# A change to a kernel

A Trainium2 kernel in raw Bass. Each change is traced through the code before it is run; then its result is given, and at the end why.

## The inputs

From the reference program:

~~~python
D_MODEL = 1024
BATCH = 1
SEQ = 256
DEPTH = 2
BLOCK = 128
EPS = 1e-6
NEG = -1e30
MLA_HEADS = 8
MLA_Q_RANK = 256
MLA_KV_RANK = 128
MLA_NOPE = 64
MLA_ROPE = 32
MLA_V = 64
MLA_WIDTH = MLA_HEADS * MLA_V
ROPE_THETA = 10000.0
SWA_HEADS = 8
SWA_KV_HEADS = 2
SWA_GROUP = SWA_HEADS // SWA_KV_HEADS
SWA_HEAD_DIM = 64
SWA_WINDOW = 128
SWA_WIDTH = SWA_HEADS * SWA_HEAD_DIM
SWA_KV_WIDTH = SWA_KV_HEADS * SWA_HEAD_DIM
DIFF_HEADS = 4
DIFF_HEAD_DIM = 64
DIFF_WIDTH = DIFF_HEADS * 2 * DIFF_HEAD_DIM
REL_BUCKETS = 32
REL_MAX_DIST = 128
REL_HEADS = SWA_HEADS + DIFF_HEADS
N_BRANCH = 3
IN_SPLITS = (MLA_Q_RANK, MLA_KV_RANK, MLA_ROPE, MLA_WIDTH,
             SWA_WIDTH, SWA_KV_WIDTH, SWA_KV_WIDTH, SWA_WIDTH,
             DIFF_WIDTH, DIFF_WIDTH, DIFF_WIDTH, DIFF_WIDTH,
             N_BRANCH * D_MODEL)
IN_COLS = sum(IN_SPLITS)
N_EVEN = (DEPTH + 1) // 2
N_ODD = DEPTH // 2
LRU_WIDTH = D_MODEL // 2
LRU_BLOCKS = 8
LRU_BLOCK = LRU_WIDTH // LRU_BLOCKS
TOP_K = 2
def setup_inputs(seed=0):
    out = dict(first_inputs(seed))
    for name, value in second_inputs(seed + 1).items():
        if name != "x":
            out[name + "_2"] = value
    return out
def setup_inputs(seed=0):
    import zlib
    import numpy as np
    out = dict(_drawn_inputs(seed))
    spreads = {}
    factors = {'g_q': 4.65,
     'sink': 8.0,
     'norm_mix_2': 2.936,
     'norm_ffn_2': 2.77,
     'norm_final_2': 8.11,
     'ev_ga_b_2': 8.0,
     'ev_gx_b_2': 8.0,
     'ev_f_b_2': 15.131,
     'od_gate_b_2': 5.156,
     'od_head_norm_2': 4.667}
    for name, (base, spread) in spreads.items():
        noise = np.random.default_rng([zlib.crc32(name.encode()), seed]).standard_normal(out[name].shape)
        drawn = base * np.exp(spread * noise) if base else spread * noise
        out[name] = __import__('jax').numpy.asarray(drawn.astype(out[name].dtype))
    for name, factor in factors.items():
        out[name] = (out[name] * factor).astype(out[name].dtype)
    return out
~~~

## The kernel

This version passes the check below. Parts that the changes do not touch are left out, as marked.

~~~python
from contextlib import ExitStack
import numpy as np
import concourse.bass as bass
from concourse import mybir
F32 = mybir.dt.float32
F32R = mybir.dt.float32r
I32 = mybir.dt.int32
U32 = mybir.dt.uint32
ALU = mybir.AluOpType
ACT = mybir.ActivationFunctionType
AX_X = mybir.AxisListType.X
P = 128
EPS = 1e-6
NEG = -1e30
HEAD = 64
# ... lines 16 to 18 left out
def shape_constants(S):
# ... lines 20 to 44 left out
    before = (j < i)
# ... lines 46 to 50 left out
    return {name: np.ascontiguousarray(a.astype(np.float32)) for name, a in out.items()}
class Ticks:
    def __init__(self, known):
        self.known, self.counts = known, {}
    def tick(self, sem, *step, by=1):
        self.counts[sem.name] = self.counts.get(sem.name, 0) + by
        self.counts[(sem.name, *step)] = self.counts[sem.name]
        return by
    def when(self, sem, *step):
        return self.known.get((sem.name, *step), 1)
def two_blocks(nc, A, C, out, known):
    _, S, D = A["x"].shape
    L = A["w_in"].shape[0]
    KD, NT = D // P, S // P
    FF = A["ev_ffn_w1_2"].shape[2]
    NE, _, FE = A["od_exp_w1_2"].shape[1:]
    SLOT, RING = 2176, 6
    ticks = Ticks(known)
    tick, when = ticks.tick, ticks.when
    ctx = ExitStack()
    dense = ExitStack()
    def sb(name, *shape, dt=F32, within=ctx):
        t = within.enter_context(nc.sbuf_tensor(name, [P, int(np.prod(shape))], dt))[:, :]
        return split(t, *shape)
    def split(t, *shape):
        if len(shape) == 2:
            return t.rearrange("p (a b) -> p a b", b=shape[1])
        if len(shape) == 3:
            return t.rearrange("p (a b c) -> p a b c", b=shape[1], c=shape[2])
# ... lines 80 to 85 stand in the diff
    EHALF, ERING = KD * BLK // 2, 14
    POOL = EHALF * ERING
    PIECE, PIECES = KD * P, 4
    with ExitStack() as over:
        sb("below_hidden", 4096, within=over)
        hidden_hi, hidden_lo = (sb("hidden_" + n, 4, S, dt=F32R, within=over) for n in ("hi", "lo"))
        sb("below_pieces", 10240, within=over)
        piece_hi, piece_lo = (sb("piece_" + n, PIECES, PIECE, dt=F32R, within=over) for n in ("hi", "lo"))
        left_hi, left_lo = (sb("left_" + n, KD, S, dt=F32R, within=over) for n in ("hi", "lo"))
    pool = ctx.enter_context(nc.sbuf_tensor("pool", [P, POOL], F32))[:, :]
    taken = [0]
    def place(*shape):
        n = int(np.prod(shape))
        t = pool[:, taken[0]:taken[0] + n]
        taken[0] += n
        assert taken[0] <= POOL, taken[0]
        return split(t, *shape)
    expert_ring = pool
    ident = sb("ident", P)
    mean = {n: sb(f"mean{n}", P) for n in (1024, 256, 128)}
# ... lines 106 to 111 stand in the diff
    probs = split(sq_flat, 4, NT, S)
    sq = split(sq_flat, KD, S)
    sbias = sb("sbias", 2 * NT * S, within=dense)
    probsT = sb("probsT", 2, NT, S, within=dense)
    zeros_sb = split(sbias, 2 * NT * S)[:, 0:512]
    sbias = split(sbias, 2, NT, S)
    tmp = sb("tmp", 2, S, within=dense)
    dense.close()
    w_hi = [sb(f"w_hi{i}", EHALF, dt=F32R) for i in range(3)]
    w_lo = [sb(f"w_lo{i}", EHALF, dt=F32R) for i in range(3)]
    xe_hi, xe_lo = sb("xe_hi", KD, P, dt=F32R), sb("xe_lo", KD, P, dt=F32R)
    hT_hi, hT_lo = sb("hT_hi", 4, P, dt=F32R), sb("hT_lo", 4, P, dt=F32R)
# ... lines 124 to 134 stand in the diff
    table_up, lines = split(flat[:, 0:12 * 384], 12, 384), flat[:, 4608:5120]
    flip, onehot_sb, window_sb = flat[:, 5120:5248], flat[0:32, 5248:5760], None
    table = place(12, 384)
    z = {b: place(4, S) for b in "abc"}
    o = {"a": z["a"], "b": z["b"], "c": place(4, S)}
    cq_flat = place(3 * S)
    cq = split(cq_flat, 3, S)
    rowsA, rowsB = cq_flat[:, 0:P], cq_flat[:, P:2 * P]
    krope = place(S)
    qn, qr, kn = place(4, S), place(2, S), place(4, S)
    va = place(NT, 512)
# ... lines 146 to 148 left out
    xin = split(xin, NT, D)
# ... lines 150 to 178 left out
    ERING_FIRST = 8
    assert taken[0] <= (ERING_FIRST - 2) * EHALF
    taken[0] = (ERING_FIRST - 2) * EHALF
    gz, go = place(8, S), place(8, S)
    assert taken[0] <= ERING_FIRST * EHALF
# ... lines 184 to 186 left out
    bank = [ctx.enter_context(nc.psum_tensor(f"bank{i}", [P, 512], F32))[:, :] for i in range(8)]
# ... lines 188 to 191 left out
    for name in ("g_pre", "g_post", "b_ada", "norm_mix_2", "norm_ffn_2"):
        vector_rows(name, A[name].rearrange("l (c p) -> (l c) p", p=P), A[name].shape[0] * A[name].shape[1] // P, rowsA)
    vector_rows("norm_final_2", A["norm_final_2"].rearrange("(c p) -> c p", p=P), KD, rowsA)
    NA = rows[-1][3]
    for name in ("g_q", "g_kv", "g_sub", "ev_conv_b_2", "ev_ga_b_2", "ev_gx_b_2", "ev_lambda_2", "od_gate_b_2",
                 "od_head_norm_2", "c"):
        vector_rows(name, A[name].rearrange("l (c p) -> (l c) p", p=P), A[name].shape[0] * A[name].shape[1] // P, rowsB)
    vector_rows("ev_conv_w_2", A["ev_conv_w_2"].rearrange("l t (c p) -> (l t c) p", p=P), 16, rowsB)
# ... lines 200 to 204 left out
    def few(n):
        cursor[0] += n
        assert cursor[0] <= 512
        return small[:, cursor[0] - n:cursor[0]]
    c_act, c_t = few(8), few(8)
    modsum, mod, gain, gpost = few(24), few(24), few(8), few(8)
    sink = few(L * 8)
    rel_bias_sb = few(12)[0:32, :]
    iota8 = few(8)
    lamv, lamp, lame = split(few(4 * L), 4, L), few(2 * L), few(2 * L)
    nlam, gsub = few(L), few(L)
    mx, nmx, den, rden, esink, scl = (split(few(8), 4, 2) for _ in range(6))
    fb, eps = few(1), few(1)
    halfb, nsp = few(8), few(4)
    lru_s, lru_p = few(4), few(4)
    MAXI = NE + 3
    assert 2 * S < 4 * (P + 1)
# ... lines 222 to 227 stand in the diff
    loaded_gla, loaded_moe = sem("loaded_gla"), sem("loaded_moe")
    x_in = sem("x_in")
    lines_out, table_in = sem("lines_out"), sem("table_in")
    slot_loaded = [sem(f"slot_loaded{i}") for i in range(RING)]
    consts_set, rows_ready = sem("consts_set"), sem("rows_ready")
    psum_ready = sem("psum_ready")
    act_step, dve_step = sem("act_step"), sem("dve_step")
    x_ready, h_ready, sq_ready, rstd_ready = sem("x_ready"), sem("h_ready"), sem("sq_ready"), sem("rstd_ready")
    left_hi_ready, left_ready = sem("left_hi_ready"), sem("left_ready")
    piece_hi_ready, piece_ready = sem("piece_hi_ready"), sem("piece_ready")
# ... lines 238 to 252 left out
    tok_ready, loaded_norm = sem("tok_ready"), sem("loaded_norm")
    pos_ready = sem("pos_ready")
    item_products, item_scalar, item_vector = sem("item_products"), sem("item_scalar"), sem("item_vector")
    expert_loaded = [sem(f"expert_loaded{i}") for i in range(ERING)]
    last_scalar, last_products, last_vector = sem("last_scalar"), sem("last_products"), sem("last_vector")
# ... lines 258 to 261 left out
    def item(key, src, shape=None, copies=None):
# ... lines 263 to 266 left out
        at = (n % RING) * SLOT
        tile = split(ring[:, at:at + int(np.prod(shape))], *shape)
# ... lines 269 to 271 left out
    def cols(name, l, a, b, k=None):
        w = A[name][l]
# ... lines 274 to 277 left out
    for l in range(L):
# ... lines 279 to 286 left out
        for key, a, b in edges:
# ... lines 288 to 294 left out
            elif key == "ckv":
# ... lines 296 to 300 left out
            if key == "za1":
# ... lines 302 to 305 left out
                ukv = A["w_ukv"][l].rearrange("p (h d) -> p h d", d=2 * HEAD)
# ... lines 307 to 329 left out
    for i in range(NF + 1):
# ... lines 331 to 333 left out
        if i > 0:
            item(("f2", i - 1), A["ev_ffn_w2_2"][0][256 * i - 256:256 * i].rearrange("(k p) n -> p k n", p=P))
# ... lines 336 to 362 left out
    def psum(eng, *key):
        eng.wait_ge(psum_ready, when(psum_ready, *key))
        return bank[known.get(("bank", *key), 0)]
# ... lines 366 to 372 left out
    SCALE = {"a": float(HEAD + ROPE) ** -0.5, "b": HEAD ** -0.5, "c": HEAD ** -0.5, "f": HEAD ** -0.5}
    def value_cols(b, i):
        if b == "c":
            return 128, i // 2, 0
        return HEAD, i // 2, HEAD * (i % 2)
    CHUNKS = 4
    NBLK = FE // BLK
    halves = []
    for blk in range(NBLK + 1):
        if blk < NBLK:
            halves += [(1, blk, 0), (1, blk, 1), (3, blk, 0), (3, blk, 1)]
        if blk > 0:
            halves += [(2, blk - 1, 0), (2, blk - 1, 1)]
# ... lines 386 to 396 stand in the diff
            if n + 1 < NBLK and q == nth[1, n + 1, 1] + 2:
                steps += [("hT", n)]
        if q == NH - 1:
            steps += [("xe", 0), ("hT", NBLK - 1)]
        return steps
    def span(sem):
        return when(sem, "end") - when(sem, "begin") if known else 0
    def at(sem, i, *step, items=0):
        return i * span(sem) + (when(sem, *step) + items * span(sem))
    scratch = nc.dram_tensor("scratch", (12, 512), F32, kind="Internal").ap()
    block = ctx.enter_context(nc.Block())
    @block.tensor
    def _(pe):
# ... lines 410 to 412 left out
        def claim(group, key, freed_by, *step):
# ... lines 414 to 417 left out
            busy[n] = (freed_by, when(freed_by, *step))
            ticks.counts[("bank", *key)] = n
            return bank[n]
# ... lines 421 to 426 left out
        def chunk(key, group, freed_by, step, K, left, right, cols=S, rows=P, base=0, fresh=None):
            b = claim(group, key, freed_by, *step)
# ... lines 429 to 434 left out
        def mean_square(key, n, scale, tile=sq, first=0):
            b = claim("gemm", ("ms", *key), rstd_ready, *key)
            for k in range(n):
                pe.wait_ge(sq_ready, when(sq_ready, *key, k))
                m = nc.tensor.matmul(b[:, 0:S], mean[scale], tile[:, first + k], start=(k == 0), stop=(k == n - 1))
# ... lines 440 to 518 left out
        def scores(u):
# ... lines 520 to 525 left out
            elif br == "b":
                pe.wait_ge(proj_ready, when(proj_ready, "kb", l, 0))
            elif br == "c":
# ... lines 529 to 532 left out
            for t in range(NT):
                s = b[:, S * t:S * t + S]
                r = slice(HEAD * (i % 2), HEAD * (i % 2) + HEAD)
                tok = slice(P * t, P * t + P)
                if br == "a":
                    nc.tensor.matmul(s, qn[r, i // 2, tok], kn[r, i // 2], start=True, stop=False)
                    r = slice(ROPE * (i % 4), ROPE * (i % 4) + ROPE)
                    m = nc.tensor.matmul(s, qr[r, i // 4, tok], krope[r, :], start=False, stop=True,
                                         tile_position=(r.start, 0))
                elif br == "b":
                    r = slice(HEAD * (i // 4), HEAD * (i // 4) + HEAD)
                    m = nc.tensor.matmul(s, qb[r, i % 4, tok], kb[r, :], start=True, stop=True)
                elif br == "c":
# ... lines 546 to 560 left out
        def values(u):
# ... lines 562 to 564 left out
            at = {"a": HEAD * i, "b": HEAD * (i // 4), "c": P * (i // 2), "f": HEAD * i}[br]
# ... lines 566 to 569 left out
            elif br == "b":
                pe.wait_ge(proj_ready, when(proj_ready, "vb", l))
            elif br == "c":
# ... lines 573 to 576 left out
            for k in range(NT):
                m = nc.tensor.matmul(b[row:row + width, 0:S], v[:, k, at:at + width], pT[:, k],
# ... lines 579 to 721 left out
        for g in range(2):
            for c in range(4):
# ... lines 724 to 726 left out
                for half in range(2):
                    r = slice(HEAD * half, HEAD * half + HEAD)
# ... lines 729 to 734 left out
        def clear_sums():
            for n in range(4):
                if 4 + n in busy:
                    pe.wait_ge(*busy.pop(4 + n))
                nc.tensor.matmul(bank[4 + n], zeros_sb[:, 0:P], zeros_sb, start=True, stop=False,
                                 skip_group_check=True)
        def down(i, j, last):
            w = take_piece(("f2", i), j)
            n = (2 * i + j) % 4
            for c in range(KD):
                m = product(bank[4 + c // 2][:, S * (c % 2):S * (c % 2) + S], [t[:, P * c:P * c + P] for t in w],
# ... lines 746 to 788 left out
        for hd in range(4):
# ... lines 790 to 796 left out
            for t in range(NT):
                tok = slice(P * t, P * t + P)
# ... lines 799 to 806 left out
                for q in range(2):
# ... lines 808 to 816 left out
                    if n < CHUNKS - 1:
                        r = slice(64 * q, 64 * q + 64)
# ... lines 819 to 855 left out
        m.then_inc(psum_ready, wrote("pos"))
        UP = [(0, 1), (2, 3)]
        Y, TB, FREE = (4, 5), 6, 7
        SC = (2, 3, 6, 7)
        def gather():
            for g, n in enumerate((FREE, 2)):
                for c in range(4):
                    for t in range(NT):
                        m = nc.tensor.matmul(bank[n][:, P * c:P * c + P], h_tok[:, t, P * (4 * g + c):P * (4 * g + c) + P],
                                             pick_tok[:, t], start=(t == 0), stop=(t == NT - 1))
                yield g, m
# ... lines 867 to 874 stand in the diff
        pe.wait_ge(route_ready, when(route_ready, "picked"))
        pe.wait_ge(tok_ready, when(tok_ready, "h", NT - 1, 1))
        for g, m in gather():
            m.then_inc(psum_ready, wrote("gather", g))
        pe.wait_ge(consts_set, when(consts_set, "hid"))
        for n in Y:
            m = nc.tensor.matmul(bank[n], hid[:, 0:P], hid, start=True, stop=True)
        m.then_inc(item_products, tick(item_products, by=max(span(item_products), 1)))
        ticks.counts[("item_products", "begin")] = ticks.counts["item_products"]
        count = pe.value_load(item_count[0:1, 0:1].bitcast(I32), min_val=NE, max_val=MAXI)
        with pe.Fori(0, count) as i:
            def weights(q, a):
                pe.wait_ge(item_vector, at(item_vector, i, "lo", q))
                return [split(w[q % 3], a, EHALF // a) for w in (w_hi, w_lo)]
            def up(blk, w, b):
                for half in range(2):
                    q = nth[w, blk, half]
                    hi, lo = weights(q, 4)
                    for k in range(4):
                        c = 4 * half + k
                        m = product(b, (xe_hi[:, c], xe_lo[:, c]), (hi[:, k], lo[:, k]), c == 0, c == KD - 1)
                    m.then_inc(item_products, tick(item_products, "half", q))
            def turn_hidden(blk):
                pe.wait_ge(item_vector, at(item_vector, i, "hid", blk))
                for c in range(4):
                    m = nc.tensor.transpose(bank[TB][:, P * c:P * c + P], hid[:, P * c:P * c + P], ident)
                m.then_inc(item_products, tick(item_products, "turned", blk))
            def down(blk):
                pe.wait_ge(item_vector, at(item_vector, i, "hT", blk))
                for half in range(2):
                    q = nth[2, blk, half]
                    hi, lo = weights(q, 2)
                    for k in range(2):
                        c = 2 * half + k
                        for n in range(2):
                            col = slice(512 * n, 512 * n + 512)
                            m = product(bank[Y[n]], (hT_hi[:, c], hT_lo[:, c]), (hi[:, k, col], lo[:, k, col]),
                                        blk == 0 and c == 0, blk == NBLK - 1 and c == 3)
                    m.then_inc(item_products, tick(item_products, "half", q))
            pe.wait_ge(item_vector, at(item_vector, i, "xe", items=-1))
            for blk in range(NBLK):
                b1, b3 = UP[blk % 2]
                if blk == 1:
                    pe.wait_ge(item_vector, at(item_vector, i, "add", 0))
                up(blk, 1, bank[b1])
                if blk == 1:
                    pe.wait_ge(item_vector, at(item_vector, i, "add", 2))
                if blk > 0:
# ... lines 923 to 929 stand in the diff
                    pe.wait_ge(item_vector, at(item_vector, i, "add", 3))
                    for t in range(NT):
                        m = nc.tensor.transpose(bank[FREE][:, P * t:P * t + P], gate_tok[:, t], ident)
                    m.then_inc(item_products, tick(item_products, "gateT"))
                if blk > 0:
                    down(blk - 1)
            pe.wait_ge(item_scalar, at(item_scalar, i, "gateT"))
            pe.wait_ge(item_vector, at(item_vector, i, "pick"))
            for g, m in gather():
                m.then_inc(item_products, tick(item_products, "gather", g))
# ... lines 940 to 946 stand in the diff
    def _(act):
        def fetch(s, dst, src, **how):
            act.dma_start(dst, src, **how).then_inc(s, tick(s, by=16))
        for dst, ap, n, end in rows:
            base = end - n if dst is rowsA else end - n - NA
            fetch(loaded_rows, dst[base:base + n, :], ap)
        ticks.counts[("loaded_rows", "all")] = ticks.counts["loaded_rows"]
        fetch(loaded_bias, rel_bias_sb, A["rel_bias"])
        fetch(loaded_bias, onehot_sb, C["onehot"])
        fetch(loaded_bias, window_sb, C["window"])
        for n, name in enumerate(("lam_q1", "lam_k1", "lam_q2", "lam_k2")):
            fetch(loaded_bias, lamv[0:HEAD, n], A[name].rearrange("l d -> d l"),
                  allow_slow_non_contiguous=True)
        ticks.counts[("loaded_bias", "all")] = ticks.counts["loaded_bias"]
        fetch(loaded_tables, sink, A["sink"].rearrange("l h -> (l h)").partition_broadcast(P))
        fetch(loaded_tables, fb[0:8, :], A["ev_f_b_2"].rearrange("l h -> h l"), allow_slow_non_contiguous=True)
# ... lines 963 to 969 left out
        nc.scalar.activation(c_t, vec("c", 0, 8), ACT.Tanh, scale=0.5).then_inc(act_step, tick(act_step, "c"))
        def modulation(l, i):
# ... lines 972 to 974 left out
            nc.scalar.activation(modsum[:, 4 * i:4 * i + 4], b[:, 0:4], ACT.Copy)\
# ... lines 976 to 978 left out
        act.dma_start(scratch, lines[0:12, :]).then_inc(lines_out, tick(lines_out, "all", by=16))
# ... lines 980 to 983 left out
        act.dma_start(table_up, shifted).then_inc(table_in, tick(table_in, "all", by=16))
# ... lines 985 to 990 left out
        def piece_upper(n):
# ... lines 992 to 998 left out
            nc.scalar.activation(piece_tiles(n, *src.shape[1:])[0], src, ACT.Copy)\
                .then_inc(piece_hi_ready, tick(piece_hi_ready, n))
        def left_upper(key, k, src, *ready):
            act.wait_ge(*ready)
            nc.scalar.activation(left_hi[:, k], src, ACT.Copy).then_inc(left_hi_ready, tick(left_hi_ready, *key, k))
# ... lines 1004 to 1007 left out
        def copy_out(key, dst, n=S):
            b = psum(act, *key)
            nc.scalar.activation(dst, b[0:dst.shape[0], 0:n], ACT.Copy).then_inc(proj_ready, tick(proj_ready, *key))
        def half_tanh(key, dst):
            b = psum(act, *key)
            nc.scalar.activation(dst, b[:, 0:S], ACT.Tanh, scale=0.5).then_inc(tanh_ready, tick(tanh_ready, *key))
        def exps(u):
# ... lines 1015 to 1017 left out
            src = bank[known.get(("bank", "s", br, l, i), 0)] if br == "a" else None
            for t in range(NT):
                s = src[:, S * t:S * t + S] if br == "a" else sbias[:, n % 2, t]
                m = nc.scalar.activation(probs[:, n % 4, t], s, ACT.Exp, bias=nmx[:, n % 4, t:t + 1],
                                         scale=SCALE["a"] if br == "a" else 1.0, accum_out=den[:, n % 4, t:t + 1])
# ... lines 1023 to 1027 left out
        def turned_out(u):
# ... lines 1029 to 1033 left out
            nc.scalar.activation(probsT[:, n % 2].rearrange("p a b -> p (a b)"), b, ACT.Copy)\
                .then_inc(probT_ready, tick(probT_ready, br, l, i))
        def squared_out(u):
            br, l, i, _ = u
            if br == "c":
# ... lines 1039 to 1041 left out
                nc.scalar.activation(o["c"][:, i // 2], b[:, 0:S], ACT.Copy)\
# ... lines 1043 to 1056 left out
        for l in range(L):
# ... lines 1058 to 1063 left out
            if l == 0:
                for i in range(12):
                    b = psum(act, "table", i)
                    nc.scalar.activation(table[:, i], b[:, 0:384], ACT.Copy)\
# ... lines 1068 to 1098 left out
            for j in range(2):
                b = psum(act, "vc", l, j)
                nc.scalar.activation(vc[:, :, 256 * j:256 * j + 256], b.rearrange("p (t n) -> p t n", t=NT), ACT.Copy)\
# ... lines 1102 to 1109 left out
            for c in range(KD):
                b = psum(act, "out", l, c)
                nc.scalar.activation(sq[:, c], b[:, 0:S], ACT.Square, scale=0.5)\
                    .then_inc(sq_ready, tick(sq_ready, "post", l, c))
                nc.scalar.activation(yo[:, c], b[:, 0:S], ACT.Copy, scale=0.5)\
# ... lines 1115 to 1127 left out
        for g, name in enumerate(("ev_ga_w_2", "ev_gx_w_2")):
            for half in range(2):
                fetch(loaded_block2, lru_w[HEAD * half:HEAD * half + HEAD, g],
                      A[name][0].rearrange("(c a) i j -> a i c j", a=2)[half])
        ticks.counts[("loaded_block2", "all")] = ticks.counts["loaded_block2"]
        for i, (name, dst) in enumerate((("xr", conv[:, :, 3:3 + S]), ("yr", yr), ("qf", qf), ("kf", kf))):
# ... lines 1134 to 1136 left out
            if name == "xr":
                act.wait_ge(clog_ready, when(clog_ready, "abs"))
                nc.scalar.activation(tmp[0:8, 0], tmp[0:8, 0], ACT.Exp, scale=-1.0)\
                    .then_inc(lru_act, tick(lru_act, "fexp"))
                act.wait_ge(lru_dve, when(lru_dve, "lam_abs"))
                nc.scalar.activation(lru_p, lru_p, ACT.Exp, scale=-1.0).then_inc(lru_act, tick(lru_act, "lam"))
# ... lines 1143 to 1145 left out
        for j in range(2):
            b = psum(act, "vf", j)
            nc.scalar.activation(vf[:, :, 256 * j:256 * j + 256], b.rearrange("p (t n) -> p t n", t=NT), ACT.Copy)\
# ... lines 1149 to 1152 left out
        for g in range(2):
            for c in range(4):
                b = psum(act, "lru", g, c)
                nc.scalar.activation((rg, ig)[g][:, c], b[:, 0:S], ACT.Tanh, scale=0.5,
# ... lines 1157 to 1161 left out
        nc.scalar.activation(conv[:, :, 0:S], conv[:, :, 0:S], ACT.Tanh, scale=float(np.sqrt(2.0 / np.pi)))\
            .then_inc(lru_act, tick(lru_act, "gelu"))
        act.wait_ge(lru_dve, when(lru_dve, "under_root"))
        nc.scalar.activation(ug, ug, ACT.Sqrt, scale=-1.0).then_inc(lru_act, tick(lru_act, "root"))
# ... lines 1166 to 1176 left out
        for p in range(UP, piece_no[("gq",), 0]):
            (name, *i), j = pieces[p]
            if name == "f3":
                n = 2 * i[0] + j
                b = bank[known.get(("bank", "up", i[0], j), 0)]
# ... lines 1182 to 1193 left out
        fetch(loaded_gla, w2lr[0:16, :], A["od_gate_w2_2"][0])
# ... lines 1195 to 1201 left out
        def values_out(j):
            b = psum(act, "gv", j)
            nc.scalar.activation(gv[:, :, 256 * j:256 * j + 256], b.rearrange("p (t n) -> p t n", t=NT), ACT.Copy)\
# ... lines 1205 to 1213 left out
        nc.scalar.activation(kintra, kintra, ACT.Exp, scale=-1.0).then_inc(gla_act, tick(gla_act, "exp"))
        act.wait_ge(gla_dve, when(gla_dve, "one"))
        nc.scalar.activation(kintra, kintra, ACT.Ln).then_inc(gla_act, tick(gla_act, "ln"))
        for hd in range(4):
            act.wait_ge(gla_dve, when(gla_dve, "b", hd))
            nc.scalar.activation(qdec[:, hd], glog[:, hd], ACT.Exp).then_inc(gla_act, tick(gla_act, "eb", hd))
            nc.scalar.activation(kintra[:, hd], glog[:, hd], ACT.Exp, scale=-1.0)\
                .then_inc(gla_act, tick(gla_act, "enb", hd))
            nc.scalar.activation(decay[:, hd], glog[:, hd, 63:256:64], ACT.Exp).then_inc(gla_act, tick(gla_act, "decay", hd))
            for n in range(CHUNKS):
                nc.scalar.activation(kstate[:, hd, 64 * n:64 * n + 64], glog[:, hd, 64 * n:64 * n + 64], ACT.Exp,
                                     scale=-1.0, bias=glog[:, hd, 64 * n + 63:64 * n + 64])\
# ... lines 1226 to 1228 left out
        for hd in range(4):
            b = psum(act, "kst", hd)
            nc.scalar.activation(kstate_t[:, hd].rearrange("p a b -> p (a b)"), b[:, 0:S], ACT.Copy)\
# ... lines 1232 to 1235 left out
            for e in range(2):
# ... lines 1237 to 1239 left out
                nc.scalar.activation(go[:, 2 * hd + e], b[:, 0:S], ACT.Copy).then_inc(gla_act, tick(gla_act, "o", hd, e))
            root("gla", hd, slot=hd)
        squares(("ffn", 1), KD, x, lambda k: (x_ready, when(x_ready, "odout", k)))
        root("ffn", 1)
        act.wait_ge(psum_ready, when(psum_ready, "ms", "ffn", 1))
        fetch(loaded_moe, before, C["before"])
        fetch(loaded_moe, iota, C["iota"])
        ticks.counts[("loaded_moe", "all")] = ticks.counts["loaded_moe"]
        for name, dst in (("h", h_tok), ("x", acc)):
            for t in range(NT):
                for g in range(2):
                    b = psum(act, name + "tok", t, g)
                    nc.scalar.activation(dst[:, t, 512 * g:512 * g + 512], b, ACT.Copy)\
# ... lines 1253 to 1259 stand in the diff
            m = nc.scalar.activation(xe_hi[:, 4 * g:4 * g + 4].rearrange("p a b -> p (a b)"), bank[GB[g]], ACT.Copy)
            if g == 0:
                m.then_inc(route_act, tick(route_act, "xe0"))
        m.then_inc(item_scalar, tick(item_scalar, by=max(span(item_scalar), 1)))
        ticks.counts[("item_scalar", "begin")] = ticks.counts["item_scalar"]
        act.wait_ge(route_ready, when(route_ready, "items"))
        count = act.value_load(item_count[0:1, 0:1].bitcast(I32), min_val=NE, max_val=MAXI)
# ... lines 1267 to 1274 stand in the diff
                act.wait_ge(item_products, at(item_products, i, "half", q - 3) if q >= 3 else
# ... lines 1276 to 1285 stand in the diff
                    elif step == "hT":
                        act.wait_ge(item_products, at(item_products, i, "turned", n))
                        nc.scalar.activation(hT_hi.rearrange("p a b -> p (a b)"), bank[6], ACT.Copy)\
# ... lines 1289 to 1295 stand in the diff
                            act.wait_ge(item_products, at(item_products, i, "gather", g))
# ... lines 1297 to 1302 stand in the diff
            nc.scalar.activation(h_tok[:, t], acc[:, t], ACT.Square, accum_out=ssum[:, t:t + 1])\
                .then_inc(last_scalar, tick(last_scalar, "square", t))
        act.wait_ge(last_scalar, when(last_scalar, "square", NT - 1))
        nc.scalar.activation(ssum, ssum, ACT.Sqrt, scale=1.0 / D, bias=eps).then_inc(last_scalar, tick(last_scalar, "root"))
    @block.vector
    def _(dve):
        V = nc.vector
        def link(m):
            m.then_inc(dve_step, tick(dve_step))
            dve.wait_ge(dve_step, ticks.counts["dve_step"])
        def bank_of(*key):
            return bank[known.get(("bank", *key), 0)]
# ... lines 1315 to 1365 left out
        for l in range(L):
            link(V.tensor_tensor(nlam[:, l:l + 1], lame[:, 2 * l + 1:2 * l + 2], lame[:, 2 * l:2 * l + 1], ALU.subtract))
# ... lines 1368 to 1422 left out
        def output(u):
# ... lines 1424 to 1428 left out
            r = slice(row, row + width)
# ... lines 1430 to 1506 left out
        def piece_lower(n):
# ... lines 1508 to 1511 left out
            hi, lo = piece_tiles(n, *src.shape[1:])
            V.tensor_tensor(lo, src, hi.bitcast(F32), ALU.subtract).then_inc(piece_ready, tick(piece_ready, n))
            freed_at[where[pieces[n][0]]] = (piece_ready, ticks.counts["piece_ready"])
        def left_lower(key, k, src):
            dve.wait_ge(left_hi_ready, when(left_hi_ready, *key, k))
            V.tensor_tensor(left_lo[:, k], src, left_hi[:, k].bitcast(F32), ALU.subtract)\
# ... lines 1518 to 1578 left out
        link(V.scalar_tensor_tensor(tmp[0:8, 1], clog[0:8, 2], 0.0, tmp[0:8, 0], ALU.min, ALU.subtract))
# ... lines 1580 to 1619 left out
        for p in range(UP, piece_no[("gq",), 0]):
            (name, *i), j = pieces[p]
            if name == "f3":
# ... lines 1623 to 1631 left out
                V.tensor_tensor(hidden_lo[:, n % 4], hidden[:, n % 4], hidden_hi[:, n % 4].bitcast(F32), ALU.subtract)\
                    .then_inc(hidden_ready, tick(hidden_ready, "parts", i, j))
            piece_lower(p + PIECES)
        def add_sums(name, *key):
            dve.wait_ge(psum_ready, when(psum_ready, *key))
            for c in range(KD):
                V.tensor_tensor(x[:, c], bank[4 + c // 2][:, S * (c % 2):S * (c % 2) + S], x[:, c], ALU.add)\
# ... lines 1639 to 1649 left out
        link(V.scalar_tensor_tensor(kstate, glog, 0.0, kintra, ALU.min, ALU.subtract))
# ... lines 1651 to 1698 left out
        for t in range(NT):
# ... lines 1700 to 1702 left out
            m = V.tensor_tensor(route[:, 8 + t, 0:1], route[:, 2 + t, 1:2], route[:, 2 + t, 0:1], ALU.subtract)
        m.then_inc(route_ready, tick(route_ready, "diff"))
        dve.wait_ge(route_act, when(route_act, "exp"))
        second_id = few(1)
# ... lines 1707 to 1731 left out
        for t in range(NT):
            link(V.tensor_scalar(gate_tok[:, t], iota, item_pos[:, t, 0:1], item_gate[:, t, 0:1], ALU.is_equal, ALU.mult))
        second, rank, mine, part = route[:, 0], route[:, 1], route[:, 2], route[:, 3]
        V.tensor_scalar(second, b[:, 16:24], float(P), None, ALU.is_gt)\
# ... lines 1736 to 1738 left out
        link(V.tensor_scalar(part[:, 0:1], rank[:, 7:8], float(NE), None, ALU.add))
        link(V.tensor_copy(item_count.bitcast(I32), part[:, 0:1]))
        link(V.tensor_tensor(rank, rank, second, ALU.subtract))
        link(V.tensor_copy(item_expert[:, 0:NE].bitcast(I32), iota8))
        for j in range(MAXI - NE):
            link(V.scalar_tensor_tensor(mine, rank, float(j), second, ALU.is_equal, ALU.mult))
            for t in range(NT):
                link(V.scalar_tensor_tensor(part, item_pos[:, t, 0:NE], float(-P), mine, ALU.add, ALU.mult))
                link(V.tensor_reduce(item_pos[:, t, NE + j:NE + j + 1], part, AX_X, ALU.add))
                link(V.tensor_tensor(part, item_gate[:, t, 0:NE], mine, ALU.mult))
                link(V.tensor_reduce(item_gate[:, t, NE + j:NE + j + 1], part, AX_X, ALU.add))
# ... lines 1750 to 1756 stand in the diff
        for g in range(2):
            dve.wait_ge(*((route_act, when(route_act, "xe0")) if g == 0 else (item_scalar, when(item_scalar, "begin"))))
            m = V.tensor_tensor(xe_lo[:, 4 * g:4 * g + 4].rearrange("p a b -> p (a b)"), bank[GB[g]],
                                xe_hi[:, 4 * g:4 * g + 4].rearrange("p a b -> p (a b)").bitcast(F32), ALU.subtract)
        m.then_inc(item_vector, tick(item_vector, by=max(span(item_vector), 1)))
        ticks.counts[("item_vector", "begin")] = ticks.counts["item_vector"]
        dve.wait_ge(tok_ready, when(tok_ready, "x", NT - 1, 1))
        count = dve.value_load(item_count[0:1, 0:1].bitcast(I32), min_val=NE, max_val=MAXI)
        def add(r, sem):
# ... lines 1766 to 1771 stand in the diff
                V.tensor_tensor(w_lo[q % 3], ring_slot(q),
                                w_hi[q % 3].bitcast(F32), ALU.subtract).then_inc(item_vector, tick(item_vector, "lo", q))
                for step, n in after(q):
                    if step == "add":
                        for r in range(4):
                            dve.wait_ge(item_products, at(item_products, i, "scatter", r))
                            add(r, item_vector)
                    elif step == "hid":
                        dve.wait_ge(item_scalar, at(item_scalar, i, "silu", n))
                        V.tensor_tensor(hid, hid, bank[2 * (n % 2) + 1], ALU.mult)\
                            .then_inc(item_vector, tick(item_vector, "hid", n))
                    elif step == "hT":
                        dve.wait_ge(item_scalar, at(item_scalar, i, "hT", n))
# ... lines 1785 to 1794 stand in the diff
                        m.then_inc(item_vector, tick(item_vector, "pick"))
                    elif step == "xe":
                        for g in range(2):
                            dve.wait_ge(item_scalar, at(item_scalar, i, "xe", g))
                            m = V.tensor_tensor(xe_lo[:, 4 * g:4 * g + 4].rearrange("p a b -> p (a b)"), bank[GB[g]],
                                                xe_hi[:, 4 * g:4 * g + 4].rearrange("p a b -> p (a b)").bitcast(F32),
# ... lines 1801 to 1806 stand in the diff
        dve.wait_ge(last_scalar, when(last_scalar, "root"))
        V.reciprocal(ssum, ssum).then_inc(last_vector, tick(last_vector, "rstd"))
        dve.wait_ge(last_vector, when(last_vector, "rstd"))
        dve.wait_ge(loaded_norm, when(loaded_norm))
        for t in range(NT):
            V.scalar_tensor_tensor(acc[:, t], acc[:, t], ssum[:, t:t + 1], norm_row, ALU.mult, ALU.mult)\
                .then_inc(last_vector, tick(last_vector, "out", t))
    @block.gpsimd
    def _(pool_engine):
        pool_engine.wait_ge(vecs_ready, when(vecs_ready, "c_act"))
        pool_engine.wait_ge(psum_ready, when(psum_ready, "mod", 0, ADA_VECTOR - 1))
        G = nc.gpsimd
        for l in range(1, L):
            for i in range(6):
                if i > 0:
                    pool_engine.wait_ge(psum_ready, when(psum_ready, "mod", l, i - 1))
                for a in range(2):
# ... lines 1824 to 1831 left out
                    for half in (4, 2):
                        pool_engine.wait_ge(ada1_step, ticks.counts["ada1_step"])
                        G.tensor_tensor(ada_product[:, 0:half], ada_product[:, 0:half], ada_product[:, half:2 * half],
# ... lines 1835 to 1839 left out
    def _(sp):
        sp.dma_start(xin, A["x"][0].rearrange("(t p) d -> p t d", p=P)).then_inc(x_in, tick(x_in, "x", by=16))
        sp.dma_start(ident, C["ident"]).then_inc(x_in, tick(x_in, "ident", by=16))
        w13 = {w: A[f"od_exp_w{w}_2"].rearrange("l e (a k p) f -> (l e) a p k f", a=2, p=P) for w in (1, 3)}
        w2 = A["od_exp_w2_2"].rearrange("l e (a k p) n -> (l e) a p k n", k=2, p=P)
        def load(e, q):
            w, blk, half = halves[q]
            dst = ring_slot(q)
            if w == 2:
                src, dst = w2[e, 2 * blk + half], split(dst, 2, D)
            else:
                src, dst = w13[w][e, half][:, :, BLK * blk:BLK * blk + BLK], split(dst, 4, BLK)
            sp.dma_start(dst, src).then_inc(expert_loaded[q % ERING], 16)
        sp.wait_ge(loaded_rows, when(loaded_rows, "all"))
        for n, (_, copies) in enumerate(stream):
            if n >= RING:
                sp.wait_ge(*freed_at[n - RING])
            for tile, src in copies:
                sp.dma_start(tile, src).then_inc(slot_loaded[n % RING], 16)
        sp.wait_ge(psum_ready, when(psum_ready, "ms", "gla", 3))
        for q in range(ERING - 2):
            load(0, q)
        sp.wait_ge(psum_ready, when(psum_ready, "odout", KD - 1))
        for q in range(ERING - 2, ERING):
            load(0, q)
        sp.wait_ge(route_ready, when(route_ready, "items"))
        count = sp.value_load(item_count[0:1, 0:1].bitcast(I32), min_val=NE, max_val=MAXI)
        def expert(i):
            return sp.value_load(item_expert[0:1, bass.ds(i, 1)].bitcast(I32), min_val=0, max_val=NE - 1)
        with sp.Fori(0, count - 1) as i:
            e, following = expert(i), expert(i + 1)
            for q in range(NH):
                sp.wait_ge(item_vector, at(item_vector, i, "lo", q))
                if q + ERING < NH:
                    load(e, q + ERING)
                else:
                    load(following, q + ERING - NH)
        e = expert(count - 1)
# ... lines 1878 to 1883 stand in the diff
        sp.wait_ge(stored, ticks.counts["stored"])
    ctx.close()
    return ticks.counts
_INS = ['x', 'c', 'w_ada', 'b_ada', 'g_pre', 'g_post', 'w_in', 'g_q', 'w_uq', 'g_kv', 'w_ukv', 'sink', 'lam_q1',
        'lam_k1', 'lam_q2', 'lam_k2', 'g_sub', 'w_o_mla', 'w_o_swa', 'w_o_diff', 'w_out', 'rel_bias', 'norm_mix_2',
        'norm_ffn_2', 'norm_final_2', 'ev_w_in_2', 'ev_conv_w_2', 'ev_conv_b_2', 'ev_ga_w_2', 'ev_ga_b_2',
        'ev_gx_w_2', 'ev_gx_b_2', 'ev_lambda_2', 'ev_f_b_2', 'ev_w_out_2', 'ev_ffn_w1_2', 'ev_ffn_w3_2',
        'ev_ffn_w2_2', 'od_w_in_2', 'od_gate_w2_2', 'od_gate_b_2', 'od_head_norm_2', 'od_w_out_2', 'od_router_2',
        'od_exp_w1_2', 'od_exp_w3_2', 'od_exp_w2_2']
def kernel(**inputs):
    import concourse.bacc as bacc
# ... lines 1895 to 1898 left out
    for _ in range(3):
        nc = bacc.Bacc("TRN2", target_bir_lowering=False, num_devices=1)
        A = {n: nc.dram_tensor(f"in_{n}", a.shape, mybir.dt.from_np(a.dtype), kind="ExternalInput").ap()
             for n, a in arrays.items()}
        C = {n: nc.dram_tensor(f"const_{n}", a.shape, F32, kind="ExternalInput").ap() for n, a in constants.items()}
        out = nc.dram_tensor("out", arrays["x"].shape, F32, kind="ExternalOutput").ap()
        known = two_blocks(nc, A, C, out, known)
    feeds = {f"in_{n}": a for n, a in arrays.items()} | {f"const_{n}": a for n, a in constants.items()}
    r = run_bass_kernel_spmd(nc, [feeds], core_ids=[0])
    return r.results[0]["out"]
~~~

## The check

Each version is built for the chip and then run in the instruction-level simulator with its race detector on. The run must end, and the outputs must be finite and agree with the reference within bounds. A version can fail by a data race, a semaphore race, a deadlock, NaN or inf, wrong values, a read of memory that it has not written, or a refusal by the build. The simulator fills memory that was never written with NaN and refuses most reads of bytes that still belong to an earlier tile.

## Change 1, to the kernel above

~~~diff
--- before.py
+++ after.py
@@ -80,6 +80,8 @@
         return t
     def sem(name):
         return ctx.enter_context(nc.semaphore(name))
+    with ExitStack() as under:
+        y_hi, y_lo = (sb("y_" + n, D, dt=F32R, within=under) for n in ("hi", "lo"))
     x = sb("x", KD, S)
     h = sb("h", KD, S)
     BLK = 512
@@ -106,6 +108,9 @@
     vecs = sb("vecs", 192)
     small = sb("small", 512)
     ones_sb = sb("ones", P)
+    with ExitStack() as under:
+        sb("below_slots", 2 * NT * P, within=under)
+        slots = sb("slots", S, dt=F32R, within=under)
     rstd = sb("rstd", 4, S)
     ring = sb("ring", RING * SLOT, within=dense)
     sq_flat = sb("sq", KD * S, within=dense)
@@ -124,11 +129,10 @@
     hid = sb("hid", BLK)
     h_tok = sb("h_tok", NT, D)
     acc = h.rearrange("p a b -> p (a b)").rearrange("p (t d) -> p t d", t=NT)
-    x_flat = x.rearrange("p a b -> p (a b)")
-    norm_row, y_sb = x_flat[:, 0:D], x_flat[:, D:2 * D]
+    norm_row = pool[:, 0:D]
     rstd_flat = rstd.rearrange("p a b -> p (a b)")
     pick_tok, gate_tok = split(rstd_flat[:, 0:NT * P], NT, P), split(rstd_flat[:, NT * P:2 * NT * P], NT, P)
-    gateT = rstd_flat[:, 2 * NT * P:3 * NT * P]
+    gate_sink = rstd_flat[:, 3 * NT * P:4 * NT * P]
     before, iota = mean[256], mean[128]
     flat = place(3 * KD * S)
     gates = split(flat, 24, S)
@@ -222,6 +226,7 @@
     route = split(few(16 * 8), 16, 8)
     item_pos, item_gate = split(few(NT * (MAXI + 1)), NT, MAXI + 1), split(few(NT * (MAXI + 1)), NT, MAXI + 1)
     item_expert, item_count = few(MAXI + 1), few(1)
+    slot_gate = few(1)
     ssum = few(2)
     loaded_rows, loaded_bias, loaded_tables = sem("loaded_rows"), sem("loaded_bias"), sem("loaded_tables")
     loaded_block2 = sem("loaded_block2")
@@ -386,11 +391,12 @@
     NH = len(halves)
     assert NH % 3 == 0 and NH % ERING == 0
     nth = {hf: q for q, hf in enumerate(halves)}
+    NORM_AT = NH - ERING_FIRST
     def ring_slot(q):
         n = (q + ERING_FIRST) % ERING
         return expert_ring[:, EHALF * n:EHALF * n + EHALF]
     def after(q):
-        steps = []
+        steps = [("y", 0)] * (q == 1)
         for n in range(NBLK):
             if q == nth[3, n, 1] + 2:
                 steps += [("add", 0)] * (n == 0) + [("hid", n)] + [("gateT", 0)] * (n == 1) + [("pick", 0)] * (n == 2)
@@ -867,8 +873,10 @@
         def scatter():
             for r, n in enumerate(SC):
                 t, half = divmod(r, 2)
-                yield r, nc.tensor.matmul(bank[n], gateT[:, P * t:P * t + P], y_sb[:, 512 * half:512 * half + 512],
-                                          start=True, stop=True)
+                for part in (y_hi, y_lo):
+                    m = nc.tensor.matmul(bank[n], slots[:, P * t:P * t + P], part[:, 512 * half:512 * half + 512],
+                                         start=part is y_hi, stop=part is y_lo)
+                yield r, m
         for n in range(8):
             if n in busy:
                 pe.wait_ge(*busy[n])
@@ -923,7 +931,7 @@
                     turn_hidden(blk - 1)
                 up(blk, 3, bank[b3])
                 if blk == 0:
-                    pe.wait_ge(item_scalar, at(item_scalar, i, "y"))
+                    pe.wait_ge(item_vector, at(item_vector, i, "y"))
                     for r, m in scatter():
                         m.then_inc(item_products, tick(item_products, "scatter", r))
                 if blk == 1:
@@ -940,7 +948,7 @@
             turn_hidden(NBLK - 1)
             down(NBLK - 1)
         ticks.counts[("item_products", "end")] = ticks.counts["item_products"]
-        pe.wait_ge(last_scalar, when(last_scalar, "y"))
+        pe.wait_ge(last_vector, when(last_vector, "y"))
         for r, m in scatter():
             m.then_inc(last_products, tick(last_products, r))
     @block.scalar
@@ -1253,7 +1261,6 @@
                         .then_inc(tok_ready, tick(tok_ready, name, t, g))
         act.wait_ge(route_ready, when(route_ready, "diff"))
         nc.scalar.activation(route[:, 8:10, 1:2], route[:, 8:10, 0:1], ACT.Exp).then_inc(route_act, tick(route_act, "exp"))
-        act.dma_start(norm_row, A["norm_final_2"].partition_broadcast(P)).then_inc(loaded_norm, tick(loaded_norm, by=16))
         GB = (7, 2)
         for g in range(2):
             psum(act, "gather", g)
@@ -1267,8 +1274,8 @@
         def copy_results(sem, wait, *step):
             act.wait_ge(*wait)
             for n in range(2):
-                m = nc.scalar.activation(y_sb[:, 512 * n:512 * n + 512], bank[4 + n], ACT.Copy)
-            m.then_inc(sem, tick(sem, *step))
+                nc.scalar.activation(y_hi[:, 512 * n:512 * n + 512], bank[4 + n], ACT.Copy, scale=slot_gate)\
+                    .then_inc(sem, tick(sem, *step, n))
         with act.Fori(0, count) as i:
             for q, (w, blk, half) in enumerate(halves):
                 act.wait_ge(expert_loaded[q % ERING], i * (16 * NH // ERING) + 16 * (q // ERING + 1))
@@ -1276,10 +1283,11 @@
                             at(item_products, i, "half", q - 3 + NH, items=-1))
                 nc.scalar.activation(w_hi[q % 3], ring_slot(q), ACT.Copy)\
                     .then_inc(item_scalar, tick(item_scalar, "hi", q))
-                if q == 1:
-                    copy_results(item_scalar, (item_products, at(item_products, i, "half", NH - 1, items=-1)), "y")
                 for step, n in after(q):
-                    if step == "hid":
+                    if step == "y":
+                        act.wait_ge(item_scalar, at(item_scalar, i, "gateT", items=-1))
+                        copy_results(item_scalar, (item_products, at(item_products, i, "half", NH - 1, items=-1)), "y")
+                    elif step == "hid":
                         act.wait_ge(item_products, at(item_products, i, "half", nth[3, n, 1]))
                         nc.scalar.activation(hid, bank[2 * (n % 2)], ACT.Silu)\
                             .then_inc(item_scalar, tick(item_scalar, "silu", n))
@@ -1289,7 +1297,7 @@
                             .then_inc(item_scalar, tick(item_scalar, "hT", n))
                     elif step == "gateT":
                         act.wait_ge(item_products, at(item_products, i, "gateT"))
-                        nc.scalar.activation(gateT, bank[7][:, 0:S], ACT.Copy)\
+                        nc.scalar.activation(gate_sink, bank[7][:, 0:S], ACT.Copy, accum_out=slot_gate)\
                             .then_inc(item_scalar, tick(item_scalar, "gateT"))
                     elif step == "xe":
                         for g in range(2):
@@ -1297,6 +1305,7 @@
                             nc.scalar.activation(xe_hi[:, 4 * g:4 * g + 4].rearrange("p a b -> p (a b)"), bank[GB[g]],
                                                  ACT.Copy).then_inc(item_scalar, tick(item_scalar, "xe", g))
         ticks.counts[("item_scalar", "end")] = ticks.counts["item_scalar"]
+        act.wait_ge(item_scalar, at(item_scalar, count, "gateT", items=-1))
         copy_results(last_scalar, (item_products, at(item_products, count, "half", NH - 1, items=-1)), "y")
         for t in range(NT):
             act.wait_ge(last_vector, when(last_vector, "add", 2 * t + 1))
@@ -1750,7 +1759,8 @@
             link(V.tensor_tensor(part, iota8, mine, ALU.mult))
             link(V.tensor_reduce(second_id, part, AX_X, ALU.add))
             link(V.tensor_copy(item_expert[:, NE + j:NE + j + 1].bitcast(I32), second_id))
-        link(V.memset(gateT, 0.0))
+        link(V.tensor_scalar(slots, gate_tok.rearrange("p a b -> p (a b)"), 2.0, None, ALU.is_gt))
+        link(V.memset(slot_gate, 0.0))
         V.memset(hid, 0.0).then_inc(consts_set, tick(consts_set, "hid"))
         m = V.memset(item_expert[:, MAXI:MAXI + 1].bitcast(I32), 0).then_inc(route_ready, tick(route_ready, "items"))
         GB = (7, 2)
@@ -1766,6 +1776,13 @@
             t, half = divmod(r, 2)
             a = acc[:, t, 512 * half:512 * half + 512]
             V.tensor_tensor(a, bank[(2, 3, 6, 7)[r]], a, ALU.add).then_inc(sem, tick(sem, "add", r))
+        def lower_results(sem, wait):
+            for n in range(2):
+                dve.wait_ge(*wait(n))
+                half = slice(512 * n, 512 * n + 512)
+                m = V.scalar_tensor_tensor(y_lo[:, half], bank[4 + n], slot_gate, y_hi[:, half].bitcast(F32), ALU.mult,
+                                           ALU.subtract)
+            m.then_inc(sem, tick(sem, "y"))
         with dve.Fori(0, count) as i:
             for q, (w, blk, half) in enumerate(halves):
                 dve.wait_ge(item_scalar, at(item_scalar, i, "hi", q))
@@ -1785,10 +1802,14 @@
                         V.tensor_tensor(hT_lo.rearrange("p a b -> p (a b)"), bank[6],
                                         hT_hi.rearrange("p a b -> p (a b)").bitcast(F32), ALU.subtract)\
                             .then_inc(item_vector, tick(item_vector, "hT", n))
+                    elif step == "y":
+                        lower_results(item_vector, lambda n: (item_scalar, at(item_scalar, i, "y", n)))
+                    elif step == "gateT":
+                        dve.wait_ge(item_products, at(item_products, i, "gateT"))
+                        V.tensor_scalar(slots, bank[7][:, 0:S], 0.0, None, ALU.is_gt)
                     elif step == "pick":
                         for t in range(NT):
                             V.tensor_scalar(pick_tok[:, t], iota, item_pos[:, t, bass.ds(i + 1, 1)], None, ALU.is_equal)
-                        dve.wait_ge(item_products, at(item_products, i, "gateT"))
                         for t in range(NT):
                             m = V.tensor_scalar(gate_tok[:, t], iota, item_pos[:, t, bass.ds(i + 1, 1)],
                                                 item_gate[:, t, bass.ds(i + 1, 1)], ALU.is_equal, ALU.mult)
@@ -1801,6 +1822,7 @@
                                                 ALU.subtract)
                         m.then_inc(item_vector, tick(item_vector, "xe"))
         ticks.counts[("item_vector", "end")] = ticks.counts["item_vector"]
+        lower_results(last_vector, lambda n: (last_scalar, when(last_scalar, "y", n)))
         for r in range(4):
             dve.wait_ge(last_products, when(last_products, r))
             add(r, last_vector)
@@ -1878,6 +1900,8 @@
         for q in range(NH - ERING):
             sp.wait_ge(item_vector, at(item_vector, count, "lo", q, items=-1))
             load(e, q + ERING)
+        sp.wait_ge(item_vector, at(item_vector, count, "lo", NORM_AT, items=-1))
+        sp.dma_start(norm_row, A["norm_final_2"].partition_broadcast(P)).then_inc(loaded_norm, tick(loaded_norm, by=16))
         for t in range(NT):
             sp.wait_ge(last_vector, when(last_vector, "out", t))
             sp.dma_start(out[0, P * t:P * t + P, :], acc[:, t]).then_inc(stored, tick(stored, by=16))
~~~

### Trace

1. The hunks, in order.
- `y_hi`, `y_lo`: F32R, D=1024 each, on an `under` stack closed before `x`.
- `slots`: F32R, 256 floats after 512, on a stack closed before `rstd`.
- `norm_row` moves to `pool[:, 0:D]`; `y_sb` and `gateT` go; `gate_sink` is floats 768..1023 of rstd.
- `slot_gate = few(1)`; `NORM_AT = NH - ERING_FIRST`; `after(1)` starts with `("y", 0)`.
- PE `scatter` does two matmuls per bank (2, 3, 6, 7); it waits on `item_vector`/`last_vector` "y".
- ACT: the norm DMA goes; `copy_results` scales by `slot_gate` and ticks per half; "y" becomes a step; "gateT" accumulates into `slot_gate`; a wait precedes the last copy.
- DVE: initial `slots` and `slot_gate`, `lower_results`, steps "y" and "gateT"; "pick" loses its wait.
- SP: norm DMA after "lo" NORM_AT.

2. Addresses. `x` is KD*S = 8*256 = 2048 floats and y_hi+y_lo is 2048, so they cover x exactly. `slots` starts 512 floats past rstd's start, the old place of `gateT`: pick is 0..255, gate 256..511, slots 512..767, sink 768..1023. No overlap. The stacks close, so there is no growth except one float in `small`. The printed `few` calls with L=2, NE=8, MAXI=11 reach about 400 of 512; lines 200 to 204 are left out.

3. Is x dead when y_hi is written? ACT itself copies every "xtok" bank to `acc` after `psum(act, ...)`, so the PE transposes of x finished before ACT reaches the loop. DVE writes y_lo after `dve.wait_ge(tok_ready, when(tok_ready, "x", NT - 1, 1))`. Closed. The old `norm_row` DMA into x is gone too.

4. First trip, i=0. ACT at q=1 waits `at(item_scalar, 0, "gateT", items=-1)`, that is begin+k-span, with begin=span: k, already met by the "begin" increment. It waits `half NH-1` of the previous item, which equals begin of `item_products`, signalled by the zero products into banks 4 and 5. `slot_gate` was memset under `link` before "items" was signalled, and ACT waits on "items". y_hi = 0. DVE waits `(item_scalar, "y", n)`, then y_lo = 0*0 - 0 = 0. `slots` holds `gate_tok > 2.0`; routing weights of a softmax do not exceed 1, so it is all zeros and written. The scatter adds zero.

5. Middle trip. PE runs up(1) q=0,1 and up(3) q=2,3, then waits item_vector "y". Does that wait close a cycle? ACT's q=3 needs only half 0, and "y" at q=1 needs only the previous item's half NH-1, whose inputs came at q=NH-1 of that trip. DVE's "y" needs ACT's "y". No cycle. PE overwrites banks 4 and 5 in `down(0)` at blk 1, after that wait; DVE's "y" rides its second read, and ACT's reads precede it. ACT on bank 5 may overlap DVE on bank 4, which are different banks. Per bank, `wait(n)` orders ACT before DVE.

6. `slot_gate`. ACT writes it by `accum_out` in "gateT" of item i; ACT reads it as a scale at item i+1 after waiting for that tick. DVE reads it after "y". The next write waits on products "gateT", which PE issues after its wait for item_vector "y". Both directions are ordered. ScalarE takes scale as a [128,1] pointer operand and has an accumulator output, as the Trainium skill's ScalarE page says. `accum_out=den[...]` shows the same form in use, without a preceding clear printed.

7. Arithmetic. A slot holds at most one token of an item, so the sum over 256 transposed gates is that token's gate, and `is_gt 0` is its one-hot. Unselected entries have gate 0. Thus slots^T times gate*y equals the old gateT^T times y. y_hi+y_lo splits the scaled result; both matmuls into a bank use start on hi and stop on lo. All operands are F32R, K=128, N=512: one bank. The STT has one PSUM tensor input and one SBUF tensor input, which the PSUM page allows.

8. `slots` lifetime. DVE writes it after products "gateT", which PE signals after that trip's scatter; matmuls complete in program order. PE reads it next after item_vector "y" of the next trip, later on the same DVE queue. Step order: "gateT" is at n=1, "pick" at n=2, so gate_tok is rewritten after DVE's own wait for the transpose. PE's gather into bank 7 waits item_scalar "gateT" and item_vector "pick", the latter after DVE's bank 7 read. Closed.

9. Bank 7 in "gateT": is ACT's read ordered with DVE's? ACT: `act.wait_ge(item_products, ... "gateT")` then reads `bank[7][:, 0:S]`. DVE: the same wait, then reads the same columns. DVE's preceding wait is "silu" 1, which comes before ACT's gateT read; neither waits on the other afterwards. So no semaphore orders these two reads. The PSUM page says ScalarE-read with VectorE-read on one bank and quadrant collides on the chip when simultaneous. Both are reads, so no byte depends on their order. In time, after silu 1 ACT goes to its 256-column copy (about 186+213 ns plus what the accumulator costs). DVE first does the 512-column `hid` multiply, one PSUM operand, at 1x (over 530 ns), and then reads bank 7. If the transpose is done by silu's end, ACT is finished first; if it lands later than the multiply, the two would start together. PE issues the transposes right after up(3, blk 1), whose last half also starts silu, and add 3 was at q=5, so the early case is expected. This stays an open hazard: possible as a bank conflict, not a value race.

10. `norm_row`. Slot 0 of the ring is held by q with (q+8)%14 = 0; NH%14=0, so q=NH-8=NORM_AT is its last holder. SP waits "lo" NORM_AT of item count-1, by which DVE has read the slot and ACT before it. No later load touches slot 0, since the last item loads only up to q=NH-1. DVE waits `loaded_norm` before reading. The issue precedes the output DMAs, and nothing earlier needs it. Closed.

11. Tail. ACT waits gateT of the last item, copies y with last_scalar ticks 1 and 2; DVE waits each, ticks last_vector "y" = 1; PE scatters; DVE adds. ACT's squares wait for "add". Acyclic. `gate_sink` is rewritten by ACT alone, unread.

12. Weighing. Values, waits, lifetimes and aliases hold. The riskiest access is DVE's `V.tensor_scalar(slots, bank[7][:, 0:S], ...)` beside ACT's read of that bank: a read pair, without a write, likely kept apart by the `hid` multiply on DVE. A detector that counts unordered reads of a bank as a conflict would give B; otherwise the version should pass. PE's waits on "gateT" and "pick" close its write side. A pass is forecast, with B as the clear alternative.

Verdict before the run: it passes the check (chance of passing: 62 in 100).

### Result

The version failed with a data race.

~~~text
PsumBankConflict: PSUM bank conflict (core 0): DVE READ(bank7) and the earlier Activation READ(bank7) both use PSUM bank 7, partitions 0-31, and nothing orders them: the earlier instruction is Activation instruction #815 and engine DVE is only synchronized with Activation instructions through #814.
Prior Instruction I-8895 : ACT Activation wait:S[item_products]>=R[Activation_tmp_8892] out=[dt.float32@rstd_set+768:[[1024, 128], [1, 256]], dt.float32@small_set+395:[[512, 128], [1, 1]]] in=[dt.float32@bank7_set:[[512, 128], [1, 256]], 0, 1, 0] func=ActivationFunctionType.Copy  update:S[item_scalar]++1
Current Instruction I-11606 : DVE TensorScalarPtr wait:S[item_products]>=R[DVE_tmp_11603] out=[dt.float32r@slots_set:[[256, 128], [1, 256]]] in=[dt.float32@bank7_set:[[512, 128], [1, 256]], 0] op0=AluOpType.is_gt reverse0=False op1=AluOpType.bypass reverse1=False apply_transpose=False is_tensor_scalar_addr=False is_scalar_tensor_tensor=False is_tensor_tensor_scan=False negate_second_output=False 
~~~

## Trying a fix

Step 9 found this: I-8895 is ACT's `gate_sink` copy, #815, and I-11606 is DVE's `slots` comparison, both reading bank 7, with DVE synchronized only through #814. A repair can order the two reads; DVE can wait for ACT's existing "gateT" tick, which itself follows PE's transposes.

~~~diff
--- before.py
+++ after.py
@@ -1806,5 +1806,5 @@
                         lower_results(item_vector, lambda n: (item_scalar, at(item_scalar, i, "y", n)))
                     elif step == "gateT":
-                        dve.wait_ge(item_products, at(item_products, i, "gateT"))
+                        dve.wait_ge(item_scalar, at(item_scalar, i, "gateT"))
                         V.tensor_scalar(slots, bank[7][:, 0:S], 0.0, None, ALU.is_gt)
                     elif step == "pick":
~~~

ACT ticks `item_scalar` "gateT" when its read of bank 7 completes, after waiting for PE's transposes, so DVE's read follows both. ACT's step needs only PE, and PE needs "add" 3, which DVE signals earlier, so no cycle forms. PE's gather still waits for "pick", after DVE's read. No semaphore total changes. The remaining risk is a second fault in the change that the early stop hid, such as in the final copy or the norm load; the printed waits there look closed. Chance of passing: 88 in 100.

The patched version passed the check.

The pass confirms that one wait on `item_scalar` "gateT" orders the two reads and that no later fault stops the check; the patched version was not run on a chip. It cures the fault. It gives up the overlap of the two bank 7 reads, which had to go; the wait on PE's transposes now reaches DVE through ACT.

## Why change 1 failed

The deciding rule is in the message and agrees with the PSUM page of the Trainium skill: accesses of two engines to one bank and quadrant need an order, two reads included. Before the change DVE also waited on products "gateT", but only to rewrite `gate_tok`; ACT alone read the bank there.

On trn2 the page measures such a read pair as a collision on every execute when the two overlap, mostly with wrong data. The hazard is real; whether these two overlap was not run.

The trace in hindsight. Step 9 found the exact pair and wrote "no semaphore orders these two reads", then set it aside. Its "Both are reads, so no byte depends on their order" does not hold on the chip: by the PSUM page colliding readers mostly get wrong data.

It then leaned on durations: 186+213 ns for ACT's copy against over 530 ns for DVE's multiply. Durations order nothing; the check asks for an order between the two instructions. Step 12 repeated the error with "likely kept apart by the `hid` multiply" and ranked an unordered access below a pass.

Two identical `item_products` "gateT" waits, with no wait of one engine on the other between them and the two reads, were enough to forecast a data race. The trace named no second fault, and the patched version showed none.

To carry over. When a change makes a second engine read a PSUM bank and quadrant that ScalarE or VectorE already reads, look for a chain of waits that orders one read after the other, directly or through a third engine; a common wait on the producing matmul or transpose, or a difference in instruction durations, is not an order.
